# Normalised block of bidirectional mLSTM heads, masked attention heads and output projection

A Trainium2 kernel in raw Bass, and a series of changes to it. Each change is traced through the code, then its result is given.

The kernel normalises the input, projects it piece by piece with weights split into a high and a low part, and runs four mLSTM heads over 16 chunk steps each, then eight attention heads, then a 16-tile output projection with a residual. Each engine runs one program; loops over heads and tiles are `Fori` loops, with the first head unrolled and the attention work of a head running one trip behind its projection. The matrix products go to the eight banks of `ps`: among others, `psS` (banks 4 and 5) holds scores and root mean squares, and banks 6 and 7 hold square sums and attention values. Head results leave through `gate` and `zg` to `y_dram`, and are loaded back into `yblk` for the output projection. Explicit semaphore waits with running counts order all engines and DMAs.

## The inputs

The reference program's inputs, by name, type and shape:

~~~text
x: float32 [1, 1024, 2048]
norm_w: float32 [1, 2048]
w_in: float32 [1, 2048, 8208]
b_gates: float32 [1, 16]
q_norm_w: float32 [1, 128]
k_norm_w: float32 [1, 128]
m_norm_w: float32 [1, 1024]
w_out: float32 [1, 2048, 2048]
~~~

## The kernel

This version passes the check below. Parts that the changes do not touch are left out, as marked.

~~~python
from contextlib import ExitStack
import numpy as np
import concourse.bass as bass
from concourse import mybir
F32 = mybir.dt.float32
F32R = mybir.dt.float32r
ALU = mybir.AluOpType
ACT = mybir.ActivationFunctionType
P = 128
D_MODEL = 2048
SEQ = 1024
KT = D_MODEL // P
HALF = 512
TB = SEQ // P
PIECES = 4
KP = KT // PIECES
LEAD = 2
ATT_HEADS = 8
ROT = 32
M_HEADS = 4
A_TILES = 4
M_TILES = 8
A_PIECES = A_TILES * PIECES
M_PIECES = M_TILES * PIECES
G_PIECE = PIECES
A_PIECE = G_PIECE + M_HEADS * M_PIECES
O_PIECE = A_PIECE + ATT_HEADS * A_PIECES
O_TILES = D_MODEL // P
N_PIECE = O_PIECE + O_TILES * PIECES
G_TILE, A_TILE, O_TILE = G_PIECE // PIECES, A_PIECE // PIECES, O_PIECE // PIECES
EPS = 1e-6
NEG = -1e30
V1 = 258
MV = 257
STEPS = 2 * TB
MASK_W = SEQ + P * (TB - 1)
def chunk_of(n):
    return n if n < TB else STEPS - 1 - n
def build_program(nc, xT, w_all, vecs, norm_cols, m_cols, att_mask, rope, eye, tri, y_dram, outT):
    with ExitStack() as ctx:
        def sb(name, shape, dt=F32):
            return ctx.enter_context(nc.sbuf_tensor(name, shape, dt))
        def sem(name):
            return ctx.enter_context(nc.semaphore(name))
# ... lines 45 to 58 left out
        A_FL = 12672
        arena = sb("arena", [P, A_FL])
        def view(at, n):
            return arena[:, at:at + n]
# ... lines 63 to 87 left out
        ps = ctx.enter_context(nc.psum_tensor("ps", [P, 8, HALF], F32))
        psP = ps[:, 0:2, :]
        psS = ps[:, 4:6, :].rearrange("p b k -> p (b k)")
        def flat(b):
            return ps[:, b:b + 2, :].rearrange("p b k -> p (b k)")
# ... lines 93 to 123 left out
        m_kw = sem("m_kw")
        m_num = sem("m_num")
        m_upd = sem("m_upd")
        m_c = sem("m_c")
# ... lines 128 to 133 left out
        m_rs = sem("m_rs")
        m_hn = sem("m_hn")
        m_htr = sem("m_htr")
        m_y = sem("m_y")
        m_out = sem("m_out")
        p_held = sem("p_held")
        a_qk_out = sem("a_qk_out")
        a_sq = sem("a_sq")
        a_ssum = sem("a_ssum")
        a_rms = sem("a_rms")
        a_rope = sem("a_rope")
        a_cs = sem("a_cs")
        a_s = sem("a_s")
        a_m = sem("a_m")
        a_e = sem("a_e")
        a_r = sem("a_r")
        a_p = sem("a_p")
        a_t = sem("a_t")
        a_ta = sem("a_ta")
        a_td = sem("a_td")
        a_pv = sem("a_pv")
        a_y = sem("a_y")
        a_vst = sem("a_vst")
        a_vtr = sem("a_vtr")
        a_va = sem("a_va")
        a_vd = sem("a_vd")
        a_z = sem("a_z")
        a_zg = sem("a_zg")
        a_out = sem("a_out")
        o_in = [sem(f"o_in{i}") for i in range(2)]
        o_hi = sem("o_hi")
# ... lines 165 to 170 left out
        def _(sp):
            sp.dma_start(vec[:], vecs).then_inc(consts, 16)
            sp.dma_start(ncol[:], norm_cols).then_inc(consts, 16)
            sp.dma_start(mcol[:], m_cols).then_inc(consts, 16)
            sp.dma_start(ident[:], eye).then_inc(consts, 16)
            sp.dma_start(tri_m[:], tri).then_inc(consts, 16)
            for rnd in range(2):
                for kt in range(KT):
                    n = rnd * KT + kt
                    if n >= 4 and n - 4 < KT:
                        sp.wait_ge(x_sq, n - 3)
                    if n - 4 >= KT:
                        sp.wait_ge(h_full, n - 4 - KT + 1)
                    sp.dma_start(xblk[:, n % 4, :], xT[kt]).then_inc(x_in[n % 4], 16)
                    if rnd == 0 and kt < PIECES:
                        sp.dma_start(w_raw[:, kt, :], w_all[kt]).then_inc(w_landed[kt], 16)
            with sp.Fori(1, N_PIECE // PIECES) as tile:
                for s in range(PIECES):
                    sp.wait_ge(w_lo_done, (tile - 1) * PIECES + s + 1)
                    sp.dma_start(w_raw[:, s, :], w_all[bass.ds(tile * PIECES + s, 1)].rearrange("a p n -> p (a n)")
                                 ).then_inc(w_landed[s], 16)
        def weight_hi(act, tile, s):
            act.wait_ge(w_landed[s], (tile + 1) * 16)
            if not (isinstance(tile, int) and tile == 0):
                act.wait_ge(w_used, (tile - 1) * PIECES + s + 1)
            nc.scalar.copy(w_hi[:, s, :], w_raw[:, s, :]).then_inc(w_hi_done, 1)
        def weight_lo(dve, tile, s):
            dve.wait_ge(w_hi_done, tile * PIECES + s + 1)
            nc.vector.tensor_tensor(w_lo[:, s, :], w_raw[:, s, :], w_hi[:, s, :].bitcast(F32), ALU.subtract
                                    ).then_inc(w_lo_done, 1)
        def piece(pe, tile, s, per_block=None):
            pe.wait_ge(w_lo_done, tile * PIECES + s + 1)
            if s == 0 and not (isinstance(tile, int) and tile == 0):
# ... lines 204 to 219 left out
        def projected(pe):
            pass
        @block.tensor
        def _(pe):
# ... lines 224 to 231 left out
            def transposes(src, bank, n, done):
                for b in range(n):
                    t = nc.tensor.transpose(ps[:, bank + b // 4, (b % 4) * P:(b % 4 + 1) * P], src(b), ident[:])
                    if b % 4 == 3:
                        t.then_inc(done, 1)
            def block_made(kt):
                pe.wait_ge(h_lod, kt + 1)
            for s in range(PIECES):
                piece(pe, 0, s, block_made)
            def gate_columns():
                pe.wait_ge(g_dve, GD_ROWS)
                for b in range(2 * TB):
                    src = (gr[3] if b < TB else gr[1])[0:64, (b % TB) * P:(b % TB + 1) * P]
                    t = nc.tensor.transpose(ps[:, 4 + b // TB, (b % TB) * 64:(b % TB + 1) * 64], src, ident[0:64, 0:64])
                t.then_inc(g_pe, 1)
            def step_inputs(j, n):
                c, d = chunk_of(n), n // TB
                cols = slice(c * P, (c + 1) * P)
                if n == 0:
                    pe.wait_ge(m_sel, j + 1)
                    pe.wait_ge(m_qk, 2 * j + 2)
                if n > 0 or not isinstance(j, int) or j > 0:
                    pe.wait_ge(m_ops, 16 * j + n)
                    pe.wait_ge(m_kw, 16 * j + n)
                nc.tensor.matmul(ps[:, 6, 0:P], sel[:, 2 * d, :], rows[:, cols], start=True, stop=True)
                nc.tensor.matmul(ps[:, 6, P:2 * P], sel[:, 2 * d + 1, :], rows[:, cols], start=True, stop=True)
                nc.tensor.matmul(ps[:, 6, 2 * P:3 * P], kT[:, cols], qT[:, cols], start=True, stop=True)
                nc.tensor.transpose(ps[:, 7, 0:P], kT[:, cols], ident[:]).then_inc(m_x, 1)
            def step_products(j, n):
                c, i = chunk_of(n), n % 2
                first = n % TB == 0
                pe.wait_ge(m_ops, 16 * j + n + 1)
                if n == 0:
                    pe.wait_ge(m_va, 2 * j + 2)
                    pe.wait_ge(m_vd, 2 * j + 2)
                if n > 0 or not isinstance(j, int) or j > 0:
                    pe.wait_ge(m_h, 16 * j + n)
                mm = nc.tensor.matmul(ps[:, 4, 0:MV], chunkbuf[:, i, 1, :], v1[:, c, 0:MV], start=True, stop=first)
                if not first:
                    pe.wait_ge(m_c, 16 * j + n)
                    mm = nc.tensor.matmul(ps[:, 4, 0:MV], chunkbuf[:, i, 2, :], cst[:, n % 2, 0:MV],
                                          start=False, stop=True)
                mm.then_inc(m_num, 1)
                pe.wait_ge(m_kw, 16 * j + n + 1)
                if first and (n > 0 or not isinstance(j, int) or j > 0):
                    pe.wait_ge(m_c, 16 * j + n)
                nc.tensor.matmul(ps[:, 5, 0:MV], chunkbuf[:, i, 3, :], v1[:, c, 0:MV], start=True, stop=True
                                 ).then_inc(m_upd, 1)
            def m_value_transposes(j, half):
                pe.wait_ge(m_vst, 2 * j + half + 1)
                if half == 1:
                    pe.wait_ge(m_va, 2 * j + 1)
                    pe.wait_ge(m_vd, 2 * j + 1)
                elif not (isinstance(j, int) and j == 0):
                    pe.wait_ge(m_y, 4 * j)
                transposes(lambda b: vst[:, b * P:(b + 1) * P], 2, TB, m_vtr)
            def m_output_transposes(j, e):
                pe.wait_ge(m_hn, 8 * j + 8)
                if e == 1:
                    pe.wait_ge(m_y, 4 * j + 2)
                transposes(lambda b: hbuf[:, b * 256 + e * P:b * 256 + (e + 1) * P], 2, TB, m_htr)
            def mlstm_pe(j, first):
                for u in range(M_PIECES):
                    piece(pe, j * M_TILES + G_TILE + u // PIECES, u % PIECES)
                    if first and u == 4:
                        gate_columns()
                    if not first and u in (1, 2):
                        m_output_transposes(j - 1, u - 1)
                    if u in (4, 8):
                        m_value_transposes(j, u // 4 - 1)
                    if u >= 16:
                        step_products(j, u - 16)
                    if 15 <= u < 31:
                        step_inputs(j, u - 15)
            mlstm_pe(0, True)
            with pe.Fori(1, M_HEADS) as j:
                mlstm_pe(j, False)
            def square_sums(n):
                pe.wait_ge(a_sq, n + 1)
                if not isinstance(n, int) or n > 0:
                    pe.wait_ge(a_rms, n)
                for i in range(2):
                    mm = nc.tensor.matmul(ps[:, 6 + i, :], ones[:], prob[:, 0, i * HALF:(i + 1) * HALF],
                                          start=True, stop=True)
                mm.then_inc(a_ssum, 1)
            def scores(g, i):
                if i == 0:
                    pe.wait_ge(a_rope, 14 * g + 14)
                else:
                    pe.wait_ge(a_m, 8 * g + i)
                for c in range(2):
                    mm = nc.tensor.matmul(ps[:, 4 + c, :], qT[:, i * P:(i + 1) * P], kT[:, c * HALF:(c + 1) * HALF],
                                          start=True, stop=True)
                mm.then_inc(a_s, 1)
            def prob_transposes(g, i):
                pe.wait_ge(a_p, 8 * g + i + 1)
                if i == 0:
                    pe.wait_ge(a_va, g + 1)
                    pe.wait_ge(a_vd, g + 1)
                else:
                    pe.wait_ge(a_ta, 8 * g + i)
                    pe.wait_ge(a_td, 8 * g + i)
                transposes(lambda b: prob[:, i % 2, b * P:(b + 1) * P], 2, TB, a_t)
            def values(g, j, tail):
                if j == 3 and not tail:
                    pe.wait_ge(a_rms, 2 * g + 3)
                pe.wait_ge(a_ta, 8 * g + 2 * j + 2)
                pe.wait_ge(a_td, 8 * g + 2 * j + 2)
                if j > 0:
                    pe.wait_ge(a_y, 4 * g + j)
                for b in range(TB):
                    mm = nc.tensor.matmul(ps[:, 6 + j % 2, 0:256], vtok[:, b, :], pT[:, b, :],
                                          start=b == 0, stop=b == TB - 1)
                mm.then_inc(a_pv, 1)
            def value_transposes(h):
                pe.wait_ge(a_vst, h + 1)
                transposes(lambda b: vst[:, b * P:(b + 1) * P], 2, TB, a_vtr)
            def attention_units(g, u, tail=False):
                if u == 0:
                    square_sums(2 * g + 1)
                if 4 <= u <= 11:
                    scores(g, u - 4)
                if u in (8, 10, 12, 14):
                    values(g, (u - 8) // 2, tail)
                if 6 <= u <= 13:
                    prob_transposes(g, u - 6)
            def attention_pe(h, first):
                for u in range(A_PIECES):
                    piece(pe, h * A_TILES + A_TILE + u // PIECES, u % PIECES)
                    if first and u in (1, 2):
                        m_output_transposes(M_HEADS - 1, u - 1)
                    if not first:
                        attention_units(h - 1, u)
                    if u == 13:
                        if not first:
                            pe.wait_ge(a_y, 4 * h - 1)
                        square_sums(2 * h)
                    if u == 15:
                        value_transposes(h)
            attention_pe(0, True)
            with pe.Fori(1, ATT_HEADS) as h:
                attention_pe(h, False)
            for u in range(A_PIECES):
                attention_units(ATT_HEADS - 1, u, True)
            def y_made(kt):
                pe.wait_ge(o_lo, kt + 1)
            for s in range(PIECES):
                piece(pe, O_TILE, s, y_made)
            with pe.Fori(O_TILE + 1, O_TILE + O_TILES) as tile:
                for s in range(PIECES):
                    piece(pe, tile, s)
        GA_BIAS = 1
        @block.scalar
        def _(act):
            act.wait_ge(prep, 2)
            for kt in range(KT):
                act.wait_ge(x_in[kt % 4], 16 * (kt // 4 + 1))
                if kt >= 4:
                    act.wait_ge(x_sum, kt - 3)
                nc.scalar.activation(hblk[:, kt % 4, :], xblk[:, kt % 4, :], ACT.Square).then_inc(x_sq, 1)
            for s in range(LEAD):
                weight_hi(act, 0, s)
            act.wait_ge(x_sum, KT)
            nc.scalar.activation(xrs[:], flat(6), ACT.Sqrt, bias=vec[:, 4:5], scale=1.0 / D_MODEL).then_inc(x_rms, 1)
            for kt in range(KT):
                act.wait_ge(h_full, kt + 1)
                nc.scalar.copy(h_hi[:, kt, :], hblk[:, kt % 4, :]).then_inc(h_hid, 1)
            def ahead(piece_at):
                tile, s = piece_at
                weight_hi(act, tile + (s + LEAD) // PIECES, (s + LEAD) % PIECES)
            def read_out(tile, out, func=ACT.Copy, scale=1.0, done=None):
                nc.scalar.activation(out, flat(0), func, scale=scale).then_inc(proj_free, 1)
            def tile_end(tile):
                act.wait_ge(w_used, (tile + 1) * PIECES)
# ... lines 406 to 409 left out
            def gate_rows():
                act.wait_ge(g_dve, GD_SPLIT)
                nc.scalar.activation(gr[4][0:64, :], gr[2][0:64, :], ACT.Abs).then_inc(g_act, 1)
                act.wait_ge(g_act, 1)
                nc.scalar.activation(gr[4][0:64, :], gr[4][0:64, :], ACT.Exp, scale=-1.0).then_inc(g_act, 1)
                act.wait_ge(g_act, 2)
                nc.scalar.activation(gr[4][0:64, :], gr[4][0:64, :], ACT.Ln, bias=1.0).then_inc(g_act, 1)
                act.wait_ge(g_dve, GD_INTER)
                nc.scalar.activation(gr[5][0:64, :], gr[5][0:64, :], ACT.Exp).then_inc(g_act, 1)
            def gate_cols():
                act.wait_ge(g_pe, 1)
                for d in range(2):
                    src = ps[:, 5, :].rearrange("p (c r) -> p c r", r=64)[:, :, 32 * d:32 * d + M_HEADS]
                    nc.scalar.activation(e_cols[:, :, d, :], src, ACT.Exp, scale=-1.0).then_inc(g_act, 1)
            def m_step(j, n):
                c, d, i = chunk_of(n), n // TB, n % 2
                act.wait_ge(m_t, 16 * j + n + 1)
                if n >= 2 or not isinstance(j, int) or j > 0:
                    act.wait_ge(m_upd, 16 * j + n - 1)
                nc.scalar.activation(chunkbuf[:, i, 0, :], chunkbuf[:, i, 0, :], ACT.Exp, bias=gc[:, c, d:d + 1]
                                     ).then_inc(m_w, 1)
                act.wait_ge(m_w, 16 * j + n + 1)
                end = 0 if d else P - 1
                nc.scalar.activation(chunkbuf[:, i, 3, :], ps[:, 7, 0:P], ACT.Copy,
                                     scale=chunkbuf[:, i, 0, end:end + 1]).then_inc(m_kw, 1)
            def mlstm_act(j, first):
                tile0 = j * M_TILES + G_TILE
# ... lines 437 to 495 left out
            def m_square_sums(j):
                for c in range(TB):
                    if c == 0:
                        act.wait_ge(m_h, 16 * j + 16)
                    nc.scalar.activation(chunkbuf[:, 0, 0:2, :].rearrange("p k t -> p (k t)"),
                                         hbuf[:, c * 256:(c + 1) * 256], ACT.Square,
                                         accum_out=small[:, 16 + c:17 + c]).then_inc(m_ss, 1)
                    act.wait_ge(m_ss, 8 * j + c + 1)
                nc.scalar.activation(small[:, 24:32], small[:, 16:24], ACT.Sqrt, bias=vec[:, 4:5], scale=1.0 / 256
                                     ).then_inc(m_rms, 1)
# ... lines 506 to 508 left out
            def squares(n, src):
                nc.scalar.activation(prob[:, 0, :], src, ACT.Square).then_inc(a_sq, 1)
            def root(n):
                act.wait_ge(a_ssum, n + 1)
                nc.scalar.activation(psS, flat(6), ACT.Sqrt, bias=vec[:, 4:5], scale=1.0 / P).then_inc(a_rms, 1)
            def exponentials(g, i):
                act.wait_ge(a_m, 8 * g + i + 1)
                nc.scalar.activation(prob[:, i % 2, :], prob[:, i % 2, :], ACT.Exp, bias=small[:, i % 2:i % 2 + 1],
                                     scale=-1.0, accum_out=small[:, 2 + i % 2:3 + i % 2]).then_inc(a_e, 1)
            def take_probs(g, i):
                act.wait_ge(a_t, 16 * g + 2 * i + 1)
                if i % 2 == 0 and i > 0:
                    act.wait_ge(a_pv, 4 * g + i // 2)
                nc.scalar.copy(pT[:, 0:4, (i % 2) * P:(i % 2 + 1) * P], ps[:, 2, :].rearrange("p (b q) -> p b q", q=P)
                               ).then_inc(a_ta, 1)
            def attention_ops(g, u):
                if u == 0:
                    act.wait_ge(a_rope, 14 * g + 7)
                    squares(2 * g + 1, kT[:])
                    root(2 * g + 1)
                if 6 <= u <= 13:
                    take_probs(g, u - 6)
                if 4 <= u <= 11:
                    exponentials(g, u - 4)
            def attention_act(h, first):
                tile0 = h * A_TILES + A_TILE
                for u in range(A_PIECES):
# ... lines 536 to 540 left out
                    if u == 3:
                        tile_end(tile0)
                        if first:
                            act.wait_ge(m_g, 2 * M_HEADS)
                        nc.scalar.copy(vst[:], flat(0)).then_inc(a_vst, 1)
                        act.wait_ge(a_vst, h + 1)
                        act.sem_inc(proj_free, 1)
                    if u == 7:
                        tile_end(tile0 + 1)
                        if first:
                            act.wait_ge(m_y, 4 * M_HEADS)
                        else:
                            act.wait_ge(a_zg, h)
# ... lines 554 to 563 left out
                    if u == 13:
                        if not first:
                            act.wait_ge(a_t, 16 * h - 2)
                        else:
                            act.wait_ge(m_out, 16 * M_HEADS)
                        squares(2 * h, qT[:])
                        root(2 * h)
# ... lines 571 to 598 left out
        def _(dve):
            nc.vector.memset(ones[:], 1.0).then_inc(ones_set, 1)
            dve.wait_ge(consts, 80)
            nc.vector.tensor_scalar(vec[:, 3:4], vec[:, 0:1], -float(P) ** -0.5, None, ALU.mult).then_inc(prep, 1)
            nc.vector.memset(vec[:, 4:5], EPS).then_inc(prep, 1)
            dve.wait_ge(x_rms, 1)
            nc.vector.reciprocal(xrs[:], xrs[:]).then_inc(x_rs, 1)
            dve.wait_ge(x_rs, 1)
            def low_part(kt):
                dve.wait_ge(h_hid, kt + 1)
                nc.vector.tensor_tensor(h_lo[:, kt, :], hblk[:, kt % 4, :], h_hi[:, kt, :].bitcast(F32), ALU.subtract
                                        ).then_inc(h_lod, 1)
# ... lines 611 to 624 left out
            def ahead(piece_at):
                tile, s = piece_at
                weight_lo(dve, tile + (s + LEAD) // PIECES, (s + LEAD) % PIECES)
            for s in range(PIECES):
                ahead((0, s))
            dve.wait_ge(h_lod, KT)
            nc.vector.memset(v1[:, :, 256:258], 1.0).then_inc(prep, 1)
            count = [0]
            def g_step(ins):
                ins.then_inc(g_dve, 1)
                count[0] += 1
                dve.wait_ge(g_dve, count[0])
# ... lines 637 to 670 left out
            def gate_cols():
                dve.wait_ge(g_pe, 1)
                for d in range(2):
                    src = ps[:, 4, :].rearrange("p (c r) -> p c r", r=64)[:, :, 32 * d:32 * d + M_HEADS]
                    g_step(nc.vector.tensor_copy(g_cols[:, :, d, :], src))
            def m_mask(j, n):
                d, i = n // TB, n % 2
                dve.wait_ge(m_x, 16 * j + n + 1)
                if n >= 2 or not isinstance(j, int) or j > 0:
                    dve.wait_ge(m_kw, 16 * j + n - 1)
                    dve.wait_ge(m_num, 16 * j + n - 1)
                    dve.wait_ge(m_ops, 16 * j + n - 1)
                nc.vector.tensor_tensor(chunkbuf[:, i, 0, :], ps[:, 6, 0:P], tri_m[:, d, :], ALU.add).then_inc(m_t, 1)
            def m_operands(j, n):
                c, d, i = chunk_of(n), n // TB, n % 2
                end = 0 if d else P - 1
                nc.vector.tensor_tensor(chunkbuf[:, i, 2, :], qT[:, c * P:(c + 1) * P], ps[:, 6, P:2 * P], ALU.mult)
                if n >= 2 or not isinstance(j, int) or j > 0:
                    dve.wait_ge(m_c, 16 * j + n - 1)
                nc.vector.tensor_copy(small[:, 8 + i:9 + i], ps[:, 6, P + end:P + end + 1])
                dve.wait_ge(m_w, 16 * j + n + 1)
                nc.vector.tensor_tensor(chunkbuf[:, i, 1, :], ps[:, 6, 2 * P:3 * P], chunkbuf[:, i, 0, :], ALU.mult
                                        ).then_inc(m_ops, 1)
            def m_results(j, n):
# ... lines 695 to 697 left out
                if n % TB == 0:
                    nc.vector.tensor_copy(after, ps[:, 5, 0:MV]).then_inc(m_c, 1)
                else:
                    dve.wait_ge(m_c, 16 * j + n)
                    nc.vector.scalar_tensor_tensor(after, cst[:, n % 2, 0:MV], small[:, 8 + i:9 + i], ps[:, 5, 0:MV],
                                                   ALU.mult, ALU.add).then_inc(m_c, 1)
                den = ps[:, 4, 256:257]
                nc.vector.tensor_scalar(small[:, 10:11], den, ec[:, c, d:d + 1], None, ALU.max).then_inc(m_den, 1)
                dve.wait_ge(m_den, 48 * j + 3 * n + 1)
                nc.vector.scalar_tensor_tensor(small[:, 11:12], den, -1.0, small[:, 10:11], ALU.mult, ALU.max
                                               ).then_inc(m_den, 1)
                dve.wait_ge(m_den, 48 * j + 3 * n + 2)
                nc.vector.reciprocal(small[:, 12:13], small[:, 11:12]).then_inc(m_den, 1)
                dve.wait_ge(m_den, 48 * j + 3 * n + 3)
                h_at = hbuf[:, c * 256:(c + 1) * 256]
                if d == 0:
                    nc.vector.tensor_scalar(h_at, ps[:, 4, 0:256], small[:, 12:13], None, ALU.mult).then_inc(m_h, 1)
                else:
                    if n == TB:
# ... lines 717 to 719 left out
            def m_normalise(j):
                dve.wait_ge(m_rms, j + 1)
                nc.vector.reciprocal(small[:, 32:40], small[:, 24:32]).then_inc(m_rs, 1)
                dve.wait_ge(m_rs, j + 1)
                for c in range(TB):
                    nc.vector.tensor_scalar(hbuf[:, c * 256:(c + 1) * 256], hbuf[:, c * 256:(c + 1) * 256],
                                            small[:, 32 + c:33 + c], None, ALU.mult).then_inc(m_hn, 1)
            def m_outputs(j, e):
                for b in range(2):
                    dve.wait_ge(m_htr, 4 * j + 2 * e + b + 1)
                    at = gate[:, e * SEQ + b * HALF:e * SEQ + (b + 1) * HALF]
                    nc.vector.tensor_tensor(at, ps[:, 2 + b, :], at, ALU.mult).then_inc(m_y, 1)
# ... lines 732 to 757 left out
            def m_gates(j, e):
                dve.wait_ge(m_gate, 4 * j + 3 + e)
                at = gate[:, e * SEQ:(e + 1) * SEQ]
                nc.vector.scalar_tensor_tensor(at, vst[:], mw[:, e:e + 1], at, ALU.mult, ALU.mult).then_inc(m_g, 1)
            mw = small[:, 40:42]
            mlstm_dve(0, True)
            with dve.Fori(1, M_HEADS) as j:
                mlstm_dve(j, False)
            def rotate(n, qk, w, tmp):
                at = 7 * n
                dve.wait_ge(a_rms, n + 1)
                nc.vector.reciprocal(psS, psS).then_inc(a_rope, 1)
                dve.wait_ge(a_rope, at + 1)
                nc.vector.scalar_tensor_tensor(qk, qk, w, psS, ALU.mult, ALU.mult).then_inc(a_rope, 1)
                dve.wait_ge(a_rope, at + 2)
                nc.vector.memset(small[:, 48:49], 0.0)
                nc.vector.stream_shuffle(tmp[0:ROT, :], qk[0:ROT, :], mask=[(r + ROT // 2) % ROT for r in range(ROT)]
                                         ).then_inc(a_rope, 1)
                dve.wait_ge(a_rope, at + 3)
                nc.vector.tensor_tensor(tmp[0:ROT, :], tmp[0:ROT, :], sin[0:ROT, :], ALU.mult).then_inc(a_rope, 1)
                nc.vector.tensor_tensor(qk[0:ROT, :], qk[0:ROT, :], cos[0:ROT, :], ALU.mult).then_inc(a_rope, 1)
                dve.wait_ge(a_rope, at + 5)
                nc.vector.tensor_tensor(qk[0:ROT, :], qk[0:ROT, :], tmp[0:ROT, :], ALU.add).then_inc(a_rope, 2)
            def masked(g, i):
                dve.wait_ge(a_s, 8 * g + i + 1)
                if i >= 2:
                    dve.wait_ge(a_t, 16 * g + 2 * i - 2)
                nc.vector.memset(small[:, 48:49], 0.0)
                dve.wait_ge(a_out, 16)
                at = P * (TB - 1 - i)
                nc.vector.tensor_tensor_reduce(prob[:, i % 2, :], psS, amask[:, at:at + SEQ], 1.0, -3 * NEG,
                                               ALU.add, ALU.min, small[:, i % 2:i % 2 + 1]).then_inc(a_m, 1)
            def normalised(g, i):
                dve.wait_ge(a_e, 8 * g + i + 1)
                nc.vector.reciprocal(small[:, 4 + i % 2:5 + i % 2], small[:, 2 + i % 2:3 + i % 2]).then_inc(a_r, 1)
                dve.wait_ge(a_r, 8 * g + i + 1)
                nc.vector.tensor_scalar(prob[:, i % 2, :], prob[:, i % 2, :], small[:, 4 + i % 2:5 + i % 2], None,
                                        ALU.mult).then_inc(a_p, 1)
            def attention_ops(g, u):
                if u == 0:
                    rotate(2 * g + 1, kT, vec[:, 1:2], prob[:, 1, :])
                    dve.wait_ge(a_z, g + 1)
                    dve.wait_ge(a_out, 16 * (g + 1))
                    nc.vector.tensor_copy(zg[:], zst[:]).then_inc(a_zg, 1)
                if 5 <= u <= 12:
                    normalised(g, u - 5)
                if 4 <= u <= 11:
                    masked(g, u - 4)
                if 6 <= u <= 13:
                    i = u - 6
                    dve.wait_ge(a_t, 16 * g + 2 * i + 2)
                    if i % 2 == 0 and i > 0:
                        dve.wait_ge(a_pv, 4 * g + i // 2)
                    nc.vector.tensor_copy(pT[:, 4:8, (i % 2) * P:(i % 2 + 1) * P],
                                          ps[:, 3, :].rearrange("p (b q) -> p b q", q=P)).then_inc(a_td, 1)
# ... lines 813 to 819 left out
            def attention_dve(h, first):
                tile0 = h * A_TILES + A_TILE
                for u in range(A_PIECES):
                    ahead((tile0 + u // PIECES, u % PIECES))
                    if first and u == 0:
                        m_gates(M_HEADS - 1, 1)
                        m_normalise(M_HEADS - 1)
                    if first and u in (1, 2):
                        m_outputs(M_HEADS - 1, u - 1)
                    if not first:
                        attention_ops(h - 1, u)
                    if u == 15:
# ... lines 832 to 834 left out
                        nc.vector.tensor_copy(vtok[:, 4:8, :], ps[:, 3, :].rearrange("p (b d) -> p b d", d=P)
                                              ).then_inc(a_vd, 1)
            attention_dve(0, True)
            with dve.Fori(1, ATT_HEADS) as h:
                attention_dve(h, False)
            for u in range(A_PIECES):
                attention_ops(ATT_HEADS - 1, u)
            for kt in range(KT):
                dve.wait_ge(o_hi, kt + 1)
                nc.vector.tensor_tensor(h_lo[:, kt, :], yblk[:, kt % 2, :], h_hi[:, kt, :].bitcast(F32), ALU.subtract
                                        ).then_inc(o_lo, 1)
            def output(tile, i, n2, first):
                dve.wait_ge(w_used, (tile + 1) * PIECES)
                dve.wait_ge(o_x[i], 16 * (n2 + 1))
                if not first:
                    dve.wait_ge(o_out[i], 16 * n2)
                nc.vector.tensor_tensor(oblk[:, i, :], flat(0), xres[:, i, :], ALU.add).then_inc(proj_free, 1)
            for i in range(2):
                for s in range(PIECES):
                    ahead((O_TILE + i, s))
                output(O_TILE + i, i, 0, True)
            with dve.Fori(1, O_TILES // 2 - 1) as n2:
                for i in range(2):
                    for s in range(PIECES):
                        ahead((n2 * 2 + O_TILE + i, s))
                    output(n2 * 2 + O_TILE + i, i, n2, False)
            last = O_TILES // 2 - 1
            for i in range(2):
                for s in range(PIECES if i == 0 else PIECES - LEAD):
                    ahead((O_TILE + 2 * last + i, s))
                output(O_TILE + 2 * last + i, i, last, False)
        @block.gpsimd
        def _(pool):
            pool.wait_ge(consts, 80)
            nc.gpsimd.memset(small[:, 50:51], 0.0).then_inc(p_held, 1)
            def held(k):
                pool.wait_ge(p_held, k + 1)
                nc.gpsimd.tensor_tensor(small[:, 51:52], small[:, 50:51], small[:, 50:51], ALU.add
                                        ).then_inc(p_held, 1)
            def select(j, first):
                if first:
                    pool.wait_ge(g_dve, GD_COLS)
                    pool.wait_ge(g_act, 6)
                    pool.wait_ge(prep, 3)
                else:
                    pool.wait_ge(m_h, 16 * j)
                    pool.wait_ge(m_g, 2 * j)
                at = 6 * j
                n = 0
                for d in range(2):
                    for half in range(2):
                        nc.gpsimd.tensor_copy(sel[:, 2 * d + half, :],
                                              ident[:, bass.ds(j + 64 * half + 32 * d, 1)].to_broadcast([P, P])
                                              ).then_inc(m_pick, 1)
                        n += 1
                        pool.wait_ge(m_pick, at + n)
                nc.gpsimd.tensor_copy(gc[:], g_cols[:, :, :, bass.ds(j, 1)].rearrange("p c d h -> p c (d h)")
                                      ).then_inc(m_pick, 1)
                pool.wait_ge(m_pick, at + 5)
                nc.gpsimd.tensor_copy(small[:, 40:42], mcol[:, bass.ds(2 * j, 2)]).then_inc(m_pick, 1)
                pool.wait_ge(m_pick, at + 6)
                nc.gpsimd.tensor_copy(ec[:], e_cols[:, :, :, bass.ds(j, 1)].rearrange("p c d h -> p c (d h)")
                                      ).then_inc(m_sel, 1)
            def store_mlstm(j):
                pool.wait_ge(m_y, 4 * j + 4)
                if not isinstance(j, int):
                    held(j)
                pool.dma_start(y_dram[bass.ds(2 * j, 2)].rearrange("e p t -> p e t"),
                               gate.rearrange("p (e t) -> p e t", e=2)).then_inc(m_out, 16)
            select(0, True)
            with pool.Fori(1, M_HEADS) as j:
                select(j, False)
                store_mlstm(j - 1)
            store_mlstm(M_HEADS - 1)
            pool.wait_ge(m_h, 16 * M_HEADS)
            pool.dma_start(amask[:], att_mask).then_inc(a_out, 16)
            def tables():
                pool.dma_start(cos[0:ROT, :], rope[0]).then_inc(a_cs, 16)
                pool.dma_start(sin[0:ROT, :], rope[1]).then_inc(a_cs, 16)
            tables()
            with pool.Fori(1, ATT_HEADS) as h:
                pool.wait_ge(a_pv, 4 * h)
                held(2 * h + M_HEADS - 3)
                tables()
                pool.wait_ge(a_y, 4 * h)
                held(2 * h + M_HEADS - 2)
                pool.dma_start(y_dram[bass.ds(h - 1 + 2 * M_HEADS, 1)].rearrange("e p t -> p (e t)"), zg[:]
                               ).then_inc(a_out, 16)
            pool.wait_ge(a_y, 4 * ATT_HEADS)
            pool.dma_start(y_dram[2 * M_HEADS + ATT_HEADS - 1], zg[:]).then_inc(a_out, 16)
            for kt in range(KT):
                if kt == 0:
                    pool.wait_ge(a_pv, 4 * ATT_HEADS)
                    pool.wait_ge(m_out, 16 * M_HEADS)
                    pool.wait_ge(a_out, 16 * ATT_HEADS)
                if kt == KT - 1:
                    pool.wait_ge(a_out, 16 * (ATT_HEADS + 1))
                if kt >= 2:
                    pool.wait_ge(o_lo, kt - 1)
                pool.dma_start(yblk[:, kt % 2, :], y_dram[kt]).then_inc(o_in[kt % 2], 16)
            for i in range(2):
                pool.dma_start(xres[:, i, :], xT[i]).then_inc(o_x[i], 16)
            with pool.Fori(0, O_TILES // 2 - 1) as n2:
                for i in range(2):
                    pool.wait_ge(proj_free, n2 * 2 + O_TILE + i + 1)
                    held(2 * n2 + M_HEADS - 1 + 2 * (ATT_HEADS - 1) + i)
                    pool.dma_start(outT[bass.ds(2 * n2 + i, 1)].rearrange("a p t -> p (a t)"), oblk[:, i, :]
                                   ).then_inc(o_out[i], 16)
                    pool.dma_start(xres[:, i, :], xT[bass.ds(2 * n2 + 2 + i, 1)].rearrange("a p t -> p (a t)")
                                   ).then_inc(o_x[i], 16)
            for i in range(2):
                pool.wait_ge(proj_free, O_TILE + O_TILES - 2 + i + 1)
                pool.dma_start(outT[O_TILES - 2 + i], oblk[:, i, :]).then_inc(o_out[i], 16)
            for i in range(2):
                pool.wait_ge(o_out[i], 16 * (O_TILES // 2))
GD_SPLIT = 4
GD_INTER = GD_SPLIT + 3 + TB + 2 + TB
GD_ROWS = GD_INTER + 8
GD_COLS = GD_ROWS + 2
def shape_constants():
    pos = np.arange(SEQ, dtype=np.float32)
    inv = (500000.0 ** (-np.arange(0, ROT, 2, dtype=np.float32) / ROT)).astype(np.float32)
    ang = (pos[:, None] * inv[None, :]).astype(np.float32).T
    c, s = np.cos(ang), np.sin(ang)
    rope = np.stack([np.concatenate([c, c]), np.concatenate([-s, s])]).astype(np.float32)
    rel = np.arange(MASK_W)[None, :] - np.arange(P)[:, None] - P * (TB - 1)
    n = np.zeros(rel.shape)
    for window, dil in ((128, 1), (512, 4), (2048, 16)):
        n += (rel % dil == 0) & (np.abs(rel) // dil <= window // (2 * dil))
    table = np.where(n > 0, -np.log(np.maximum(n, 1)), -NEG).astype(np.float32)
    s_, t_ = np.arange(P)[:, None], np.arange(P)[None, :]
    tri = np.stack([np.where(s_ <= t_, 0.0, NEG), np.where(s_ >= t_, 0.0, NEG)], axis=1).astype(np.float32)
    return rope, table, np.eye(P, dtype=np.float32), tri
def weight_pieces(w):
    n = w.shape[1] // P
    return w.reshape(PIECES, KP, P, n, P).transpose(3, 0, 2, 1, 4).reshape(n * PIECES, P, KP * P)
def kernel(x, norm_w, w_in, b_gates, q_norm_w, k_norm_w, m_norm_w, w_out):
# ... lines 972 to 1008 left out
    args = [nc.dram_tensor(n, a.shape, _mybir.dt.float32, kind="ExternalInput").ap() for n, a in arrays.items()]
    y_dram = nc.dram_tensor("y_dram", (KT, P, SEQ), _mybir.dt.float32, kind="Internal").ap()
    outT = nc.dram_tensor("outT_dram", (O_TILES, P, SEQ), _mybir.dt.float32, kind="ExternalOutput").ap()
# ... lines 1012 to 1015 left out
~~~

## The check

Each version is built for the chip and then run in the instruction-level simulator with its race detector on. The run must end, and the outputs must be finite and agree with the reference within bounds. A version can fail by a data race (a PSUM bank conflict among them), a semaphore race, a deadlock, NaN or inf, wrong values, a read of memory that it has not written, or a refusal by the build. The simulator fills memory that was never written with NaN and refuses most reads of bytes that still belong to an earlier tile.

## Change 1, to the kernel above

~~~diff
--- before.py
+++ after.py
@@ -914,10 +914,8 @@
             tables()
             with pool.Fori(1, ATT_HEADS) as h:
                 pool.wait_ge(a_pv, 4 * h)
-                held(2 * h + M_HEADS - 3)
                 tables()
                 pool.wait_ge(a_y, 4 * h)
-                held(2 * h + M_HEADS - 2)
                 pool.dma_start(y_dram[bass.ds(h - 1 + 2 * M_HEADS, 1)].rearrange("e p t -> p (e t)"), zg[:]
                                ).then_inc(a_out, 16)
             pool.wait_ge(a_y, 4 * ATT_HEADS)
@@ -926,9 +924,9 @@
                 if kt == 0:
                     pool.wait_ge(a_pv, 4 * ATT_HEADS)
                     pool.wait_ge(m_out, 16 * M_HEADS)
+                    pool.wait_ge(a_out, 16 * (ATT_HEADS - 1))
+                if kt == KT - 1:
                     pool.wait_ge(a_out, 16 * ATT_HEADS)
-                if kt == KT - 1:
-                    pool.wait_ge(a_out, 16 * (ATT_HEADS + 1))
                 if kt >= 2:
                     pool.wait_ge(o_lo, kt - 1)
                 pool.dma_start(yblk[:, kt % 2, :], y_dram[kt]).then_inc(o_in[kt % 2], 16)
@@ -937,7 +935,6 @@
             with pool.Fori(0, O_TILES // 2 - 1) as n2:
                 for i in range(2):
                     pool.wait_ge(proj_free, n2 * 2 + O_TILE + i + 1)
-                    held(2 * n2 + M_HEADS - 1 + 2 * (ATT_HEADS - 1) + i)
                     pool.dma_start(outT[bass.ds(2 * n2 + i, 1)].rearrange("a p t -> p (a t)"), oblk[:, i, :]
                                    ).then_inc(o_out[i], 16)
                     pool.dma_start(xres[:, i, :], xT[bass.ds(2 * n2 + 2 + i, 1)].rearrange("a p t -> p (a t)")
~~~

The change removes the `held` calls from the attention store loop and the output store loop on gpsimd, and lowers the two `a_out` waits before the `yblk` loads by 16. Two things are to be checked: whether every `yblk` load follows the stores of the `y_dram` rows it reads, and whether the stores from `zg` and `oblk` stay ordered after the writes that `a_y` and `proj_free` signal.

`a_out` receives 16 from the mask load and 16 from each of eight `zg` stores, 144 in all. The mask and seven stores already give 128, so the new waits for 112 and 128 do not cover row 15 by themselves. All eight stores are issued on the gpsimd queue before load 0. From `kt` 2 on, each load waits for `o_lo` at `kt - 1`, and the subtraction that raises `o_lo` consumes an earlier load from `yblk`.

The Trainium skill, under "DMA: Bandwidth & Descriptors", says that a gpsimd DMA gets an increment from all 16 engines and that each increment lands only after every earlier write of that engine. A completed load 0 therefore proves that all eight stores have landed, and rows 8 to 15 are read after it. Rows 0 to 7 stand behind `m_out` at 64, which is all four stores.

`held` touched only `small[:, 50:52]` and `p_held`; the remaining calls wait for 1, 2 and 3, which the memset and each other supply. `pool.wait_ge(a_y, 4 * h)` and the `proj_free` wait still stand on the issuing queue directly before their stores.

Verdict: it passes the check.

Result: the version passed the check.

## Change 2, to the kernel above

This one passes the check and is taken as given; a later change starts from it.

~~~diff
--- before.py
+++ after.py
@@ -266,6 +266,8 @@
                     pe.wait_ge(m_vd, 2 * j + 2)
                 if n > 0 or not isinstance(j, int) or j > 0:
                     pe.wait_ge(m_h, 16 * j + n)
+                nc.tensor.matmul(ps[:, 4, 0:MV], chunkbuf[:, i, 1, :], v1[:, c, 0:MV], start=True, stop=first
+                                 ).then_inc(m_num, 1 if first else 0) if False else None
                 mm = nc.tensor.matmul(ps[:, 4, 0:MV], chunkbuf[:, i, 1, :], v1[:, c, 0:MV], start=True, stop=first)
                 if not first:
                     pe.wait_ge(m_c, 16 * j + n)
@@ -308,8 +310,6 @@
                 mlstm_pe(j, False)
             def square_sums(n):
                 pe.wait_ge(a_sq, n + 1)
-                if not isinstance(n, int) or n > 0:
-                    pe.wait_ge(a_rms, n)
                 for i in range(2):
                     mm = nc.tensor.matmul(ps[:, 6 + i, :], ones[:], prob[:, 0, i * HALF:(i + 1) * HALF],
                                           start=True, stop=True)
@@ -317,7 +317,7 @@
             def scores(g, i):
                 if i == 0:
                     pe.wait_ge(a_rope, 14 * g + 14)
-                else:
+                if i > 0 or not isinstance(g, int) or g > 0:
                     pe.wait_ge(a_m, 8 * g + i)
                 for c in range(2):
                     mm = nc.tensor.matmul(ps[:, 4 + c, :], qT[:, i * P:(i + 1) * P], kT[:, c * HALF:(c + 1) * HALF],
~~~

## Change 3, on top of change 2

~~~diff
--- before.py
+++ after.py
@@ -143,6 +143,7 @@
         a_rms = sem("a_rms")
         a_rope = sem("a_rope")
         a_cs = sem("a_cs")
+        a_mask = sem("a_mask")
         a_s = sem("a_s")
         a_m = sem("a_m")
         a_e = sem("a_e")
@@ -266,8 +267,6 @@
                     pe.wait_ge(m_vd, 2 * j + 2)
                 if n > 0 or not isinstance(j, int) or j > 0:
                     pe.wait_ge(m_h, 16 * j + n)
-                nc.tensor.matmul(ps[:, 4, 0:MV], chunkbuf[:, i, 1, :], v1[:, c, 0:MV], start=True, stop=first
-                                 ).then_inc(m_num, 1 if first else 0) if False else None
                 mm = nc.tensor.matmul(ps[:, 4, 0:MV], chunkbuf[:, i, 1, :], v1[:, c, 0:MV], start=True, stop=first)
                 if not first:
                     pe.wait_ge(m_c, 16 * j + n)
@@ -310,6 +309,7 @@
                 mlstm_pe(j, False)
             def square_sums(n):
                 pe.wait_ge(a_sq, n + 1)
+                pe.wait_ge(a_rms, n)
                 for i in range(2):
                     mm = nc.tensor.matmul(ps[:, 6 + i, :], ones[:], prob[:, 0, i * HALF:(i + 1) * HALF],
                                           start=True, stop=True)
@@ -332,9 +332,7 @@
                     pe.wait_ge(a_ta, 8 * g + i)
                     pe.wait_ge(a_td, 8 * g + i)
                 transposes(lambda b: prob[:, i % 2, b * P:(b + 1) * P], 2, TB, a_t)
-            def values(g, j, tail):
-                if j == 3 and not tail:
-                    pe.wait_ge(a_rms, 2 * g + 3)
+            def values(g, j):
                 pe.wait_ge(a_ta, 8 * g + 2 * j + 2)
                 pe.wait_ge(a_td, 8 * g + 2 * j + 2)
                 if j > 0:
@@ -346,13 +344,13 @@
             def value_transposes(h):
                 pe.wait_ge(a_vst, h + 1)
                 transposes(lambda b: vst[:, b * P:(b + 1) * P], 2, TB, a_vtr)
-            def attention_units(g, u, tail=False):
+            def attention_units(g, u):
                 if u == 0:
                     square_sums(2 * g + 1)
                 if 4 <= u <= 11:
                     scores(g, u - 4)
                 if u in (8, 10, 12, 14):
-                    values(g, (u - 8) // 2, tail)
+                    values(g, (u - 8) // 2)
                 if 6 <= u <= 13:
                     prob_transposes(g, u - 6)
             def attention_pe(h, first):
@@ -372,7 +370,7 @@
             with pe.Fori(1, ATT_HEADS) as h:
                 attention_pe(h, False)
             for u in range(A_PIECES):
-                attention_units(ATT_HEADS - 1, u, True)
+                attention_units(ATT_HEADS - 1, u)
             def y_made(kt):
                 pe.wait_ge(o_lo, kt + 1)
             for s in range(PIECES):
@@ -383,7 +381,7 @@
         GA_BIAS = 1
         @block.scalar
         def _(act):
-            act.wait_ge(prep, 2)
+            act.wait_ge(prep, 3)
             for kt in range(KT):
                 act.wait_ge(x_in[kt % 4], 16 * (kt // 4 + 1))
                 if kt >= 4:
@@ -783,7 +781,7 @@
                 if i >= 2:
                     dve.wait_ge(a_t, 16 * g + 2 * i - 2)
                 nc.vector.memset(small[:, 48:49], 0.0)
-                dve.wait_ge(a_out, 16)
+                dve.wait_ge(a_mask, 16)
                 at = P * (TB - 1 - i)
                 nc.vector.tensor_tensor_reduce(prob[:, i % 2, :], psS, amask[:, at:at + SEQ], 1.0, -3 * NEG,
                                                ALU.add, ALU.min, small[:, i % 2:i % 2 + 1]).then_inc(a_m, 1)
@@ -797,7 +795,7 @@
                 if u == 0:
                     rotate(2 * g + 1, kT, vec[:, 1:2], prob[:, 1, :])
                     dve.wait_ge(a_z, g + 1)
-                    dve.wait_ge(a_out, 16 * (g + 1))
+                    dve.wait_ge(a_out, 16 * g) if not (isinstance(g, int) and g == 0) else None
                     nc.vector.tensor_copy(zg[:], zst[:]).then_inc(a_zg, 1)
                 if 5 <= u <= 12:
                     normalised(g, u - 5)
@@ -866,16 +864,17 @@
         @block.gpsimd
         def _(pool):
             pool.wait_ge(consts, 80)
-            nc.gpsimd.memset(small[:, 50:51], 0.0).then_inc(p_held, 1)
+            nc.gpsimd.memset(small[:, 50:51], 0.0).then_inc(prep, 1)
+            pool.wait_ge(prep, 3)
             def held(k):
-                pool.wait_ge(p_held, k + 1)
+                pool.wait_ge(p_held, k)
                 nc.gpsimd.tensor_tensor(small[:, 51:52], small[:, 50:51], small[:, 50:51], ALU.add
                                         ).then_inc(p_held, 1)
             def select(j, first):
                 if first:
                     pool.wait_ge(g_dve, GD_COLS)
                     pool.wait_ge(g_act, 6)
-                    pool.wait_ge(prep, 3)
+                    pool.wait_ge(prep, 4)
                 else:
                     pool.wait_ge(m_h, 16 * j)
                     pool.wait_ge(m_g, 2 * j)
@@ -907,7 +906,7 @@
                 store_mlstm(j - 1)
             store_mlstm(M_HEADS - 1)
             pool.wait_ge(m_h, 16 * M_HEADS)
-            pool.dma_start(amask[:], att_mask).then_inc(a_out, 16)
+            pool.dma_start(amask[:], att_mask).then_inc(a_mask, 16)
             def tables():
                 pool.dma_start(cos[0:ROT, :], rope[0]).then_inc(a_cs, 16)
                 pool.dma_start(sin[0:ROT, :], rope[1]).then_inc(a_cs, 16)
@@ -926,9 +925,9 @@
                 if kt == 0:
                     pool.wait_ge(a_pv, 4 * ATT_HEADS)
                     pool.wait_ge(m_out, 16 * M_HEADS)
+                    pool.wait_ge(a_out, 16 * (ATT_HEADS - 1))
+                if kt == KT - 1:
                     pool.wait_ge(a_out, 16 * ATT_HEADS)
-                if kt == KT - 1:
-                    pool.wait_ge(a_out, 16 * (ATT_HEADS + 1))
                 if kt >= 2:
                     pool.wait_ge(o_lo, kt - 1)
                 pool.dma_start(yblk[:, kt % 2, :], y_dram[kt]).then_inc(o_in[kt % 2], 16)
~~~

The change gives the mask load its own semaphore `a_mask`, renumbers the `a_out`, `prep` and `p_held` waits, restores the `a_rms` wait in `square_sums`, and removes the one in `values`. Two things are to be checked: whether each `prep` wait implies the particular writes its waiter needs, and whether `root` has read `ps` bank 7 before `values` with `j == 3` writes it.

`prep` has four increments: two vector writes to `vec`, gpsimd's memset, and the memset of `v1` behind `dve.wait_ge(h_lod, KT)`. `h_lod` needs the scalar engine past `act.wait_ge(prep, 3)`, so 3 means exactly the first three, and `select` waits for all four. `held(0)` waits for 0, after gpsimd has seen its memset counted. This place holds.

At u = 13 of trip h = 1, `square_sums(2)` first waits for `a_y` at 3, then writes banks 6 and 7 and raises `a_ssum` to 3. `root(2)` on the scalar engine then reads `flat(6)`, both banks. At u = 14, `values(0, 3)` writes `ps[:, 6 + j % 2, 0:256]`, which is bank 7.

Its waits are `a_ta` and `a_td` at 8 and `a_y` at 3. The last was met before `square_sums(2)`; the copies that raise the other two wait for no `a_rms`. The tensor engine knows only that `squares(2)` finished, through `a_sq`. So its write to bank 7 can start while `root(2)` still reads that bank on all partitions, a bank collision on the chip.

Verdict: it fails with a data race.

Result: the version failed with a data race.

~~~text
PsumBankConflict: PSUM bank conflict (core 0): PE WRITE(ps) and the earlier Activation READ(ps) both use PSUM bank 7, partitions 0-31, and nothing orders them: the earlier instruction is Activation instruction #438 and engine PE is only synchronized with Activation instructions through #437. Two engines may not access one 2048-byte PSUM bank within the same 32-partition quadrant at the same time, reads included and whether or not their bytes overlap (here partitions 0-127 on Activation and 0-127 on PE): the bank is one single-ported RAM per partition and the hardware does not arbitrate. On trn2 the NEFF runs to completion and NRT reports TRAINIUM_NC_ERROR_TYPE_PSUM_COLLISION (NRT_EXEC_COMPLETED_WITH_ERR, code 1004), a colliding read can return corrupted data and a colliding Activation or DVE write is mostly dropped; measured for every pairing of a PE write, an Activation read or write and a DVE read or write in one block, clean across quadrants and across banks. Order the two with a semaphore wait, or put them on different banks. (neuron-cc's scheduler fences such pairs, in a pass concourse does not run; Tile serializes the accesses to each PSUM bank.)
[cut]
~~~

## Change 4, to the kernel above

~~~diff
--- before.py
+++ after.py
@@ -308,8 +308,7 @@
                 mlstm_pe(j, False)
             def square_sums(n):
                 pe.wait_ge(a_sq, n + 1)
-                if not isinstance(n, int) or n > 0:
-                    pe.wait_ge(a_rms, n)
+                pe.wait_ge(a_rms, n)
                 for i in range(2):
                     mm = nc.tensor.matmul(ps[:, 6 + i, :], ones[:], prob[:, 0, i * HALF:(i + 1) * HALF],
                                           start=True, stop=True)
~~~

The change makes the `a_rms` wait in `square_sums` unconditional, so the call with `n` equal to 0 also issues a wait, for the value 0. Two things are to be checked: whether that wait builds and passes before any `root` has run, and whether for every later `n` the previous `root` has read `ps` banks 6 and 7 before `square_sums` writes them.

`square_sums` is called with the Python integer 0 from `attention_pe(0, True)`, with loop expressions inside `pe.Fori(1, ATT_HEADS)`, and with 15 in the tail. Every call except the first already issued `pe.wait_ge(a_rms, n)`, so the diff adds one wait, for 0. `wait_ge` takes 0 as a count, and a semaphore that starts at 0 meets 0 at once. The call therefore still depends on `pe.wait_ge(a_sq, n + 1)` alone, and `squares(0)` needs nothing from `root`.

For n of 1 or more, each `root` reads `flat(6)`, banks 6 and 7, and adds 1 to `a_rms` when it completes. `root(n)` waits for `a_ssum` at n + 1, which only `square_sums(n)` supplies. Before that call writes, at most n roots can have counted, so `a_rms` at n means `root(0)` to `root(n - 1)` have all finished reading.

The count is also reachable: `root(n - 1)` needs `a_ssum` at n, from `square_sums(n - 1)`, which stands earlier on the tensor queue.

Verdict: it passes the check.

Result: the version passed the check.

## Change 5, to the kernel above

~~~diff
--- before.py
+++ after.py
@@ -866,9 +866,10 @@
         @block.gpsimd
         def _(pool):
             pool.wait_ge(consts, 80)
-            nc.gpsimd.memset(small[:, 50:51], 0.0).then_inc(p_held, 1)
+            nc.gpsimd.memset(small[:, 50:51], 0.0).then_inc(prep, 1)
+            pool.wait_ge(prep, 3)
             def held(k):
-                pool.wait_ge(p_held, k + 1)
+                pool.wait_ge(p_held, k)
                 nc.gpsimd.tensor_tensor(small[:, 51:52], small[:, 50:51], small[:, 50:51], ALU.add
                                         ).then_inc(p_held, 1)
             def select(j, first):
~~~

The change moves the increment of gpsimd's memset of `small[:, 50:51]` from `p_held` to `prep`, adds a gpsimd wait for `prep` at 3, and lowers the wait in `held` by one. Two things are to be checked: whether gpsimd's wait on `prep` implies its own memset has finished, and whether the scalar engine's wait for `prep` at 2 implies both vector writes to `vec` have finished.

`prep` now receives four increments: the vector engine's `tensor_scalar` into `vec[:, 3:4]`, its `memset(vec[:, 4:5], EPS)`, gpsimd's memset of `small[:, 50:51]`, and the vector memset of `v1` behind `dve.wait_ge(h_lod, KT)`. Gpsimd waits for 3. Three vector increments could supply that without gpsimd's own memset, so this wait does not name its writer. That case needs `h_lod` at 16, and so `h_hid` from the scalar engine, which must first pass `act.wait_ge(prep, 2)`.

That wait is therefore the one met first. Both vector writes and the gpsimd memset start once `consts` reaches 80, on two engines with no order between them. If `tensor_scalar` counts 1 and gpsimd counts 2, the scalar engine passes while `vec[:, 4:5]` is not yet known to be written. If the two vector writes count first, it passes with both done.

The scalar engine later takes `bias=vec[:, 4:5]` in its `ACT.Sqrt`, relying on this wait. A count of 2 with two possible sets of writers is a semaphore race on `prep`.

Verdict: it fails with a semaphore race.

Result: the version failed with a semaphore race.

~~~text
SemaphoreRace: Activation (I-4123) waits for semaphore $122 prep >= 2, which can be met by DVE (I-5367) (incremented it to 1), DVE (I-5368) (incremented it to 2) and also by DVE (I-5367) (incremented it to 1), Pool (I-7222) (incremented it to 3): on hardware the wait may pass after either.
~~~

## Change 6, to the kernel above

~~~diff
--- before.py
+++ after.py
@@ -143,6 +143,7 @@
         a_rms = sem("a_rms")
         a_rope = sem("a_rope")
         a_cs = sem("a_cs")
+        a_mask = sem("a_mask")
         a_s = sem("a_s")
         a_m = sem("a_m")
         a_e = sem("a_e")
@@ -317,7 +318,7 @@
             def scores(g, i):
                 if i == 0:
                     pe.wait_ge(a_rope, 14 * g + 14)
-                else:
+                if i > 0 or not isinstance(g, int) or g > 0:
                     pe.wait_ge(a_m, 8 * g + i)
                 for c in range(2):
                     mm = nc.tensor.matmul(ps[:, 4 + c, :], qT[:, i * P:(i + 1) * P], kT[:, c * HALF:(c + 1) * HALF],
@@ -383,7 +384,7 @@
         GA_BIAS = 1
         @block.scalar
         def _(act):
-            act.wait_ge(prep, 2)
+            act.wait_ge(prep, 3)
             for kt in range(KT):
                 act.wait_ge(x_in[kt % 4], 16 * (kt // 4 + 1))
                 if kt >= 4:
@@ -783,7 +784,7 @@
                 if i >= 2:
                     dve.wait_ge(a_t, 16 * g + 2 * i - 2)
                 nc.vector.memset(small[:, 48:49], 0.0)
-                dve.wait_ge(a_out, 16)
+                dve.wait_ge(a_mask, 16)
                 at = P * (TB - 1 - i)
                 nc.vector.tensor_tensor_reduce(prob[:, i % 2, :], psS, amask[:, at:at + SEQ], 1.0, -3 * NEG,
                                                ALU.add, ALU.min, small[:, i % 2:i % 2 + 1]).then_inc(a_m, 1)
@@ -797,7 +798,7 @@
                 if u == 0:
                     rotate(2 * g + 1, kT, vec[:, 1:2], prob[:, 1, :])
                     dve.wait_ge(a_z, g + 1)
-                    dve.wait_ge(a_out, 16 * (g + 1))
+                    dve.wait_ge(a_out, 16 * g) if not (isinstance(g, int) and g == 0) else None
                     nc.vector.tensor_copy(zg[:], zst[:]).then_inc(a_zg, 1)
                 if 5 <= u <= 12:
                     normalised(g, u - 5)
@@ -866,16 +867,17 @@
         @block.gpsimd
         def _(pool):
             pool.wait_ge(consts, 80)
-            nc.gpsimd.memset(small[:, 50:51], 0.0).then_inc(p_held, 1)
+            nc.gpsimd.memset(small[:, 50:51], 0.0).then_inc(prep, 1)
+            pool.wait_ge(prep, 3)
             def held(k):
-                pool.wait_ge(p_held, k + 1)
+                pool.wait_ge(p_held, k)
                 nc.gpsimd.tensor_tensor(small[:, 51:52], small[:, 50:51], small[:, 50:51], ALU.add
                                         ).then_inc(p_held, 1)
             def select(j, first):
                 if first:
                     pool.wait_ge(g_dve, GD_COLS)
                     pool.wait_ge(g_act, 6)
-                    pool.wait_ge(prep, 3)
+                    pool.wait_ge(prep, 4)
                 else:
                     pool.wait_ge(m_h, 16 * j)
                     pool.wait_ge(m_g, 2 * j)
@@ -907,7 +909,7 @@
                 store_mlstm(j - 1)
             store_mlstm(M_HEADS - 1)
             pool.wait_ge(m_h, 16 * M_HEADS)
-            pool.dma_start(amask[:], att_mask).then_inc(a_out, 16)
+            pool.dma_start(amask[:], att_mask).then_inc(a_mask, 16)
             def tables():
                 pool.dma_start(cos[0:ROT, :], rope[0]).then_inc(a_cs, 16)
                 pool.dma_start(sin[0:ROT, :], rope[1]).then_inc(a_cs, 16)
@@ -926,9 +928,9 @@
                 if kt == 0:
                     pool.wait_ge(a_pv, 4 * ATT_HEADS)
                     pool.wait_ge(m_out, 16 * M_HEADS)
+                    pool.wait_ge(a_out, 16 * (ATT_HEADS - 1))
+                if kt == KT - 1:
                     pool.wait_ge(a_out, 16 * ATT_HEADS)
-                if kt == KT - 1:
-                    pool.wait_ge(a_out, 16 * (ATT_HEADS + 1))
                 if kt >= 2:
                     pool.wait_ge(o_lo, kt - 1)
                 pool.dma_start(yblk[:, kt % 2, :], y_dram[kt]).then_inc(o_in[kt % 2], 16)
~~~

The change gives the mask load its own semaphore `a_mask`, moves gpsimd's memset increment to `prep`, renumbers the `a_out`, `prep` and `p_held` waits, and extends the `a_m` wait in `scores`. Two things are to be checked: whether every `prep` wait is reachable and implies the writes its waiter needs, and whether the `a_out` waits cover the stores that `zg` and `yblk` depend on.

`prep` gets four increments: the vector writes to `vec[:, 3:4]` and `vec[:, 4:5]`, gpsimd's memset of `small[:, 50:51]`, and the vector memset of `v1`. The first three need only `consts`. The fourth stands behind `dve.wait_ge(h_lod, KT)`, and `h_lod` needs `h_hid`, raised only after `act.wait_ge(prep, 3)`. So 3 is reachable and means exactly the first three, covering `vec` and the operand of `held`, whose first wait is now for 0. `select` waits for 4, all of them.

Only the mask raises `a_mask`, so 16 means that it landed. `a_out` counts stores alone. Before head g is copied into `zg`, the vector engine waits for `16 * g`; the store of head g is issued only after `a_y` reaches `4 * (g + 1)`, so the count means heads 0 to g - 1. For g = 7 that is 112, rows 8 to 14, and the last store carries that `zg`. Row 15 is read after 128, all eight stores.

In `scores(g, 0)` the count `8 * g` comes from earlier heads' `masked` calls, issued before the `rotate` it already awaits.

Verdict: it passes the check.

Result: the version passed the check.
